# A change to a kernel

A Trainium2 kernel in raw Bass. Each change is traced through the code before it is run; then its result is given, and at the end why.

## The inputs

From the reference program:

~~~python
D_MODEL = 1024
BATCH = 1
SEQ = 256
DEPTH = 2
CHUNK = 64
Q_BLOCK = 128
HEAD_DIM = 64
N_DIFF_HEADS = D_MODEL // (2 * HEAD_DIM)
ROT_DIM = HEAD_DIM // 4
ROPE_THETA = 500000.0
CONV_WIDTH = 31
N_GROUPS = 4
EXPERTS_PER_GROUP = 8
N_EXPERTS = N_GROUPS * EXPERTS_PER_GROUP
EXPERT_TOPK = 2
D_EXPERT = D_MODEL // 2
N_MIXERS = 2
N_A = (DEPTH + 1) // 2
N_B = DEPTH // 2
EPS = 1e-6
kernel_name = "hybrid_diffattn_conformer_hmoe"
_drawn_inputs = setup_inputs
def setup_inputs(seed: int = 0) -> dict:
    key = jax.random.key(seed)
    ks = iter(jax.random.split(key, 40))
    D, DH, F, G, E, NE = D_MODEL, HEAD_DIM, D_EXPERT, N_GROUPS, EXPERTS_PER_GROUP, N_EXPERTS
    def nrm(shape, scale):
        return jax.random.normal(next(ks), shape, jnp.float32) * scale
    def gain(shape):
        return 1.0 + nrm(shape, 0.02)
    return {
        "x": nrm((BATCH, SEQ, D), 1.0),
        "attn_norm": gain((N_A, D)),
        "diff_w_in": nrm((N_A, D, 3 * D), D ** -0.5),
        "diff_q_gain": gain((N_A, DH)),
        "diff_k_gain": gain((N_A, DH)),
        "diff_lambda_q1": nrm((N_A, DH), 0.1),
        "diff_lambda_k1": nrm((N_A, DH), 0.1),
        "diff_lambda_q2": nrm((N_A, DH), 0.1),
        "diff_lambda_k2": nrm((N_A, DH), 0.1),
        "diff_subln": gain((N_A, 2 * DH)),
        "diff_w_out": nrm((N_A, D, D), D ** -0.5),
        "conv_norm": gain((N_B, D)),
        "conv_w_in": nrm((N_B, D, 2 * D), D ** -0.5),
        "conv_b_in": nrm((N_B, 2 * D), 0.02),
        "conv_dw_w": nrm((N_B, CONV_WIDTH, D), CONV_WIDTH ** -0.5),
        "conv_dw_b": nrm((N_B, D), 0.02),
        "conv_ln_g": gain((N_B, D)),
        "conv_ln_b": nrm((N_B, D), 0.02),
        "conv_w_out": nrm((N_B, D, D), D ** -0.5),
        "conv_b_out": nrm((N_B, D), 0.02),
        "ffn_norm": gain((DEPTH, D)),
        "router_group_w": nrm((DEPTH, D, G), D ** -0.5),
        "router_group_b": nrm((DEPTH, G), 0.01),
        "router_expert_w": nrm((DEPTH, G, D, E), D ** -0.5),
        "router_expert_b": nrm((DEPTH, G, E), 0.01),
        "moe_w_gate": nrm((DEPTH, NE, D, F), D ** -0.5),
        "moe_w_up": nrm((DEPTH, NE, D, F), D ** -0.5),
        "moe_w_down": nrm((DEPTH, NE, F, D), F ** -0.5),
    }
def setup_inputs(seed=0):
    import zlib
    import numpy as np
    out = dict(_drawn_inputs(seed))
    spreads = {}
    factors = {'diff_lambda_q1': 8.0,
     'conv_norm': 3.739,
     'conv_b_in': 3.38,
     'conv_ln_g': 3.241,
     'conv_ln_b': 5.036,
     'conv_dw_b': 4.77,
     'conv_b_out': 4.198,
     'router_group_b': 2.736,
     'router_expert_b': 3.315}
    for name, (base, spread) in spreads.items():
        noise = np.random.default_rng([zlib.crc32(name.encode()), seed]).standard_normal(out[name].shape)
        drawn = base * np.exp(spread * noise) if base else spread * noise
        out[name] = __import__('jax').numpy.asarray(drawn.astype(out[name].dtype))
    for name, factor in factors.items():
        out[name] = (out[name] * factor).astype(out[name].dtype)
    return out
~~~

## The kernel

This version passes the check below. Parts that the changes do not touch are left out, as marked.

~~~python
from contextlib import ExitStack
import concourse.bass as bass
from concourse import mybir
P = 128
T = 256
NT = T // P
D = 1024
KC = D // P
BANK = 512
HEADS = 8
DH = 64
ROT = DH // 8
TAPS = 31
GROUPS = 4
PER_GROUP = 8
EXPERTS = GROUPS * PER_GROUP
F = 512
FC = F // P
SLOTS = 64
FRONT = 2
PADDED = EXPERTS + 8
EPS = 1e-6
# ... lines 23 to 29 stand in the diff
MOE_PIECES = 3 * EXPERTS
MOE_BASE = (8, 8 + MOE_PIECES + 6)
CONV_BASE = 8 + MOE_PIECES
C_IDENT, C_BEFORE, C_ONES, C_IOTA, C_REV, C_MASK, C_COS, C_SIN, C_END = (
    0, 128, 256, 384, 448, 480, 864, 880, 896)
PARAM_DMAS = 1 + 2 * 8
PHASES = ("att", "moe0", "conv", "moe1")
def build(nc, x_in, consts_in, p, out):
# ... lines 38 to 41 left out
    AX = mybir.AxisListType.X
    ctx = ExitStack()
    with ctx:
        def sb(name, shape, dt=fp32):
            return ctx.enter_context(nc.sbuf_tensor(name, shape, dt))
        def sem(name):
            return ctx.enter_context(nc.semaphore(name))
# ... lines 49 to 53 left out
        norm_gain = sb("norm_gain", [P, 4, KC])
# ... lines 55 to 59 left out
        psum = ctx.enter_context(nc.psum_tensor("psum", [P, 8, BANK], fp32))
        ident = con[:, C_IDENT:C_IDENT + P]
        before = con[:, C_BEFORE:C_BEFORE + P]
        ones = con[:, C_ONES:C_ONES + P]
        iota = con[:, C_IOTA:C_IOTA + SLOTS]
        rev = con[:, C_REV:C_REV + EXPERTS]
        mask = con[:, C_MASK:C_MASK + 3 * P]
        def carve(spec):
            at, views = 0, {}
            for name, *shape in spec:
                n = 1
                for s in shape:
                    n *= s
                v = scratch[:, at:at + n]
                at += n
                if len(shape) == 2:
                    v = v.rearrange("q (a b) -> q a b", a=shape[0])
                elif len(shape) == 3:
                    v = v.rearrange("q (a b c) -> q a b c", a=shape[0], b=shape[1])
                elif len(shape) == 4:
                    v = v.rearrange("q (a b c d) -> q a b c d", a=shape[0], b=shape[1], c=shape[2])
                views[name] = v
            assert at <= SCRATCH, at
            return views
        att = carve([("qk", NT, 2 * D), ("v", NT, D), ("probs", 2, 2, T),
                     ("pT", 2, P), ("tmp", 4, DH), ("gains", 2, DH), ("subln", P), ("lam", 4, DH)])
        att["sq"] = att["probs"][:, 0].rearrange("q a b -> q (a b)")
        o_rows = h[:].rearrange("q t c k -> q t (c k)")
        oT = hT
        conv = carve([("u", KC, T + TAPS - 1), ("cv", KC, T), ("sig", 2, 2 * T), ("diag", 4, P),
# ... lines 90 to 97 stand in the diff
        ovf = carve([("wg", KC, P), ("wu", KC, P), ("wd", D), ("silu", T), ("hid", T)])
        st, at = {}, 0
        for name, n, cols in (("ss", 2, 0), ("ms", 2, 0), ("rstd", 2, 0), ("qms", 8, 0), ("qrstd", 8, 0),
# ... lines 101 to 104 left out
            st[name] = stat[:, at:at + n] if not cols else stat[:, at:at + n].rearrange("q (a b) -> q a b", b=cols)
            at += n
        arrived = [sem(f"arrived{i}") for i in range(RING)]
        piece_used = sem("piece_used")
# ... lines 109 to 114 stand in the diff
        dve_step = sem("dve_step")
        x_ready = [None] + [sem(f"x_ready_{n}") for n in PHASES[1:]] + [sem("x_final")]
        squares = [sem(f"squares_{n}") for n in PHASES]
        inv_ms = [sem(f"inv_ms_{n}") for n in PHASES]
        rstd_ready = [sem(f"rstd_{n}") for n in PHASES]
        rows_ready = [sem(f"rows_{n}") for n in PHASES]
        rows_turned = [sem(f"rows_turned_{n}") for n in PHASES]
        hT_ready = [sem(f"hT_ready_{n}") for n in PHASES]
        A = {n: sem("att_" + n) for n in (
            "qkv", "qkv_out", "ms", "rstd", "rotated", "turned", "turned_out", "scores", "scores_read", "neg_max",
            "exp", "mixed", "probs_turned", "pT_ready", "pv", "o_ready", "o_ms", "o_rstd", "o_normed", "o_turned",
            "oT_ready", "lam_sum", "lam_exp")}
        C = {n: sem("conv_" + n) for n in (
# ... lines 128 to 138 stand in the diff
            return gate_at(l, e) + 1
        def down_at(l, e):
            return 3 * e + (MOE_BASE[l] + 4) if not (isinstance(e, int) and e == EXPERTS - 1) else MOE_BASE[l] + 95
        @block.sync
        def _(sp):
            def load(place, src, slot=None, lap=None):
                slot = place % RING if slot is None else slot
                if not isinstance(place, int) or place >= RING:
                    sp.wait_ge(piece_used, place - RING + 1)
                sp.dma_start(ring[slot][:], src).then_inc(arrived[slot], 16)
# ... lines 149 to 156 left out
            def load_moe(l):
                base = MOE_BASE[l]
                load(base, up_src(p["moe_w_gate"], l, 0))
                load(base + 1, up_src(p["moe_w_up"], l, 0))
                with sp.Fori(0, 5) as i:
                    for k in range(6):
                        at = base + 2 + 3 * k
                        load(18 * i + at, up_src(p["moe_w_gate"], l, 6 * i + k + 1), at % RING)
                        load(18 * i + at + 1, up_src(p["moe_w_up"], l, 6 * i + k + 1), (at + 1) % RING)
                        load(18 * i + at + 2, down_src(l, 6 * i + k), (at + 2) % RING)
                at = base + 92
                load(at, up_src(p["moe_w_gate"], l, EXPERTS - 1))
                load(at + 1, up_src(p["moe_w_up"], l, EXPERTS - 1))
# ... lines 170 to 176 stand in the diff
            for half in range(2):
                load(ATT_BASE + 6 + half, rows(p["diff_w_out"][0], half))
            load_moe(0)
            for n, c in enumerate((0, 2, 1, 3)):
# ... lines 181 to 184 left out
            sp.wait_ge(x_ready[4], 4)
            for t in range(NT):
                sp.dma_start(out[0, t * P:(t + 1) * P, :], x[:, t, :]).then_inc(out_stored, 16)
            sp.wait_ge(out_stored, 16 * NT)
        def has_arrived(eng, place, slot=None, lap=0):
            eng.wait_ge(arrived[place % RING], 16 * (place // RING + lap + 1))
        @block.tensor
        def _(pe):
# ... lines 193 to 284 left out
            def convolution():
# ... lines 286 to 293 left out
                for n in range(4):
                    has_arrived(pe, CONV_BASE + n)
                    if n == 2:
                        pe.wait_ge(C["params"], 1)
# ... lines 298 to 306 left out
                for i, j in enumerate(PE_CONV):
                    pe.wait_ge(C["u_ready"], j // 2 + 1)
# ... lines 309 to 315 stand in the diff
                pe.wait_ge(C["u_ready"], 4)
                for j in range(KC):
                    mm = pe.matmul(psum[:, 4, 0:T], ones, conv["cv"][:, j, :], start=(j == 0), stop=(j == KC - 1))
# ... lines 319 to 334 left out
            def experts(l):
                m, base = M[l], MOE_BASE[l]
# ... lines 337 to 344 left out
                mm.then_inc(m["logits"], 1)
# ... lines 346 to 349 left out
                pe.wait_ge(m["picked"], 1)
                picked = moe["t32"]
                pe.matmul(psum[:, 5, 0:32], before, picked[:, 0, :], start=True, stop=True)
                pe.matmul(psum[:, 5, 32:64], ones, picked[:, 0, :], start=True, stop=False)
                pe.matmul(psum[:, 5, 32:64], before, picked[:, 1, :], start=False, stop=True)
# ... lines 355 to 364 stand in the diff
                    has_arrived(pe, place, lap=lap)
                    w = ring[place % RING][:].rearrange("q (c f) -> q c f", c=KC)
# ... lines 367 to 373 stand in the diff
                    pe.wait_ge(m["hid"], e + 1)
# ... lines 375 to 387 stand in the diff
                            mm = pe.matmul(psum[hf * SLOTS:(hf + 1) * SLOTS, 5, :],
# ... lines 389 to 450 stand in the diff
                    with pe.Fori(0, EXPERTS) as e:
                        pe.wait_ge(m["ov_added"], 4 * e + 1)
                        for f in range(FC):
# ... lines 454 to 465 left out
                            mm.then_inc(m["ov_freed"], 1)
            pe.wait_ge(consts_loaded, 16)
            attention()
            experts(0)
            convolution()
# ... lines 471 to 484 stand in the diff
                act.dma_start(norm_gain[:, 2 * l + 1, :], p["ffn_norm"][l].rearrange("(q c) -> q c", c=KC)).then_inc(
                    params_loaded, 16)
                act.dma_start(router_w[:, l, :, 0:GROUPS], p["router_group_w"][l].rearrange(
                    "(q c) g -> q c g", c=KC)).then_inc(params_loaded, 16)
                for g in range(GROUPS):
                    at = GROUPS + g * PER_GROUP
                    act.dma_start(router_w[:, l, :, at:at + PER_GROUP], p["router_expert_w"][l, g].rearrange(
                        "(q c) e -> q c e", c=KC)).then_inc(params_loaded, 16)
                act.dma_start(router_b[:, l, 0:GROUPS], p["router_group_b"][l].partition_broadcast(P)).then_inc(
                    params_loaded, 16)
                act.dma_start(router_b[:, l, GROUPS:], p["router_expert_b"][l].rearrange(
                    "g e -> (g e)").partition_broadcast(P)).then_inc(params_loaded, 16)
            def norm(ph):
                for t in range(NT):
# ... lines 499 to 501 left out
                    else:
                        act.wait_ge(x_ready[ph], 2 * (t + 1))
# ... lines 504 to 559 left out
            def convolution():
# ... lines 561 to 565 left out
                taps = p["conv_dw_w"][0].rearrange("w (j k) -> (w j) k", k=P)
                act.dma_start(conv["rows"][0:124, 1:3, :], taps.rearrange("(b r) k -> r b k", b=2)).then_inc(
                    conv_params_loaded, 16)
                act.dma_start(conv["b_out"], p["conv_b_out"][0].partition_broadcast(P)).then_inc(
                    conv_params_loaded, 16)
                norm(2)
                for b in range(4):
                    piece = CONV_BASE + 2 * (b // 2) + 1
                    if b == 0:
                        act.wait_ge(C["params"], 1)
# ... lines 576 to 581 left out
                    for jj in range(2):
                        j = 2 * b + jj
# ... lines 584 to 593 stand in the diff
                nc.scalar.activation(conv["rstd"], conv["mean"], ACT.Sqrt).then_inc(C["rstd"], 1)
                for j in range(KC):
                    act.wait_ge(C["scaled"], j + 1)
                    nc.scalar.activation(conv["sq"][:, j, :], conv["cv"][:, j, :], ACT.Silu,
                                         scale=conv["cols"][:, 24 + j:25 + j],
                                         bias=conv["cols"][:, 32 + j:33 + j]).then_inc(C["act"], 1)
            def experts(l):
                m = M[l]
                norm(2 * l + 1)
                act.wait_ge(m["group_in"], 1)
                nc.scalar.activation(st["ge"], st["ge"], ACT.Exp).then_inc(m["group_exp"], 1)
                act.wait_ge(m["top_in"], 1)
                nc.scalar.activation(st["e2"], st["dm"], ACT.Exp).then_inc(m["top_exp"], 1)
                def silu(e):
                    act.wait_ge(piece_used, up_at(l, e) + 1)
                    nc.scalar.activation(moe["silu"], psum[:, 4, 0:256], ACT.Silu).then_inc(m["silu"], 1)
                def hidden_out(e):
# ... lines 611 to 630 stand in the diff
                    with act.Fori(0, EXPERTS) as e:
                        for f in range(FC):
                            act.wait_ge(m["ov_gu"], FC * e + f + 1)
                            nc.scalar.activation(ovf["silu"], psum[:, 4, 0:T], ACT.Silu).then_inc(m["ov_silu"], 1)
# ... lines 635 to 639 left out
        def _(dve):
            done = [0]
            V = nc.vector
            def link(ins):
                done[0] += 1
                ins.then_inc(dve_step, 1)
                dve.wait_ge(dve_step, done[0])
            def wide(ap, axis, shape):
                return ap.unsqueeze(axis).to_broadcast(shape)
            def norm(ph):
                dve.wait_ge(squares[ph], NT)
                link(V.tensor_scalar(st["ms"], st["ss"], 1.0 / D, EPS, ALU.mult, ALU.add))
                V.reciprocal(st["ms"], st["ms"]).then_inc(inv_ms[ph], 1)
                dve.wait_ge(rstd_ready[ph], 1)
                for t in range(NT):
# ... lines 655 to 661 stand in the diff
                    t, half = r // 2, r % 2
                    dve.wait_ge(rows_turned[ph], r + 1)
                    V.tensor_tensor(hT[:, 4 * half:4 * half + 4, t * P:(t + 1) * P],
                                    psum[:, 4 + r, :].rearrange("q (a b) -> q a b", a=4),
                                    wide(norm_gain[:, ph, 4 * half:4 * half + 4], 2, [P, 4, P]),
                                    ALU.mult).then_inc(hT_ready[ph], 1)
            def attention():
# ... lines 669 to 678 stand in the diff
                    q3 = q.rearrange("q (a b) -> q a b", a=8)
                    dve.wait_ge(A["qkv_out"], n + 1)
                    link(V.tensor_tensor(att["sq"], q, q, ALU.mult))
                    link(V.tensor_reduce(st["qms"], att["sq"].rearrange("q (a b) -> q a b", a=8), AX, ALU.add))
# ... lines 683 to 686 left out
                    link(V.tensor_tensor(q3, q3, wide(att["gains"][:, n // 4, :], 1, [P, 8, DH]), ALU.mult))
# ... lines 688 to 692 left out
                    V.tensor_tensor(a[1], x2, sin, ALU.mult)
                    V.tensor_tensor(a[2], x2, cos, ALU.mult)
# ... lines 695 to 700 stand in the diff
                def biggest(u):
                    t, b = u // HEADS, u % 2
# ... lines 703 to 707 left out
                    V.scalar_tensor_tensor(out=pr, in0=psum[:, 2 * b:2 * b + 2, 0:nk], scalar=DH ** -0.5,
                                           in1=wide(mask[:, t * P:t * P + nk], 1, [P, 2, nk]), op0=ALU.mult,
                                           op1=ALU.add).then_inc(A["scores_read"], 1)
# ... lines 711 to 746 left out
                for t in range(NT):
                    for n in range(2):
                        cols = slice(n * 512, (n + 1) * 512)
                        V.tensor_tensor(x[:, t, cols], x[:, t, cols], psum[:, 2 * t + n, :], ALU.add).then_inc(
                            x_ready[1], 1)
            def convolution():
# ... lines 753 to 755 left out
                V.tensor_copy(conv["cols"], psum[:, 4, 0:40])
                V.tensor_copy(conv["taps"].rearrange("q a b -> q (a b)"), psum[:, 4, 40:288]).then_inc(C["params"], 1)
# ... lines 758 to 760 left out
                def glu(b):
# ... lines 762 to 767 left out
                    for jj in range(2):
                        j = 2 * b + jj
                        ins = V.scalar_tensor_tensor(
# ... lines 771 to 773 left out
                    ins.then_inc(C["u_ready"], 1)
                    dve.wait_ge(C["u_ready"], b + 1)
                def taps(tiles):
                    for tap in range(TAPS):
                        for j in tiles:
                            src = conv["u"][:, j, tap:tap + T]
                            if tap == 0:
                                ins = V.tensor_scalar(conv["cv"][:, j, :], src, conv["taps"][:, 0, j:j + 1],
                                                      conv["cols"][:, 16 + j:17 + j], ALU.mult, ALU.add)
                            else:
                                ins = V.scalar_tensor_tensor(
                                    out=conv["cv"][:, j, :], in0=src, scalar=conv["taps"][:, tap, j:j + 1],
                                    in1=conv["cv"][:, j, :], op0=ALU.mult, op1=ALU.add)
                        link(ins)
                glu(0)
                glu(1)
                dve.wait_ge(C["pads"], 1)
# ... lines 791 to 797 stand in the diff
                V.tensor_tensor(conv["cv"], conv["cv"], wide(conv["mean"], 1, [P, KC, T]), ALU.subtract).then_inc(
                    C["centred"], 1)
# ... lines 800 to 802 left out
                V.reciprocal(conv["mean"], conv["mean"]).then_inc(C["inv"], 1)
                dve.wait_ge(C["rstd"], 1)
                for j in range(KC):
                    V.tensor_tensor(conv["cv"][:, j, :], conv["cv"][:, j, :], conv["rstd"], ALU.mult).then_inc(
                        C["scaled"], 1)
                dve.wait_ge(piece_used, CONV_BASE + 6)
                for t in range(NT):
                    for n in range(2):
                        cols = slice(n * 512, (n + 1) * 512)
                        V.tensor_tensor(x[:, t, cols], x[:, t, cols], psum[:, 2 * t + n, :], ALU.add).then_inc(
                            x_ready[3], 1)
            def route(l):
                m = M[l]
                lg, ml, one, two, t32 = (moe[n] for n in ("logit", "ml", "one", "two", "t32"))
                dve.wait_ge(m["logits"], 1)
# ... lines 818 to 820 left out
                link(V.tensor_reduce(st["mx"], gl, AX, ALU.max))
# ... lines 822 to 826 left out
                link(V.tensor_reduce(st["mx"], st["pick"], AX, ALU.max))
# ... lines 828 to 830 left out
                link(V.tensor_reduce(st["gp"], st["ge"], AX, ALU.add))
# ... lines 832 to 840 left out
                    link(V.tensor_reduce(st["mx"], chosen, AX, ALU.max))
                    link(V.tensor_tensor(chosen, rev32, wide(st["mx"], 2, [P, NT, EXPERTS]), ALU.is_equal))
# ... lines 843 to 846 left out
                V.tensor_tensor(t32, one, two, ALU.add).then_inc(m["picked"], 1)
                V.memset(moe["posm"], -1.0)
                link(V.memset(moe["comb"], 0.0))
                dve.wait_ge(m["top_exp"], 1)
                link(V.tensor_scalar(st["m1"], st["e2"], 1.0, None, ALU.add))
                link(V.reciprocal(st["m1"], st["m1"]))
                link(V.tensor_tensor(st["m1"], st["m1"], st["gp"], ALU.mult))
                link(V.tensor_tensor(st["m2"], st["m1"], st["e2"], ALU.mult))
                link(V.tensor_tensor(one, one, wide(st["m1"], 2, [P, NT, EXPERTS]), ALU.mult))
                link(V.tensor_tensor(two, two, wide(st["m2"], 2, [P, NT, EXPERTS]), ALU.mult))
                comb = moe["comb"][:, :, FRONT:FRONT + EXPERTS]
                posm = moe["posm"][:, :, FRONT:FRONT + EXPERTS]
                link(V.tensor_tensor(comb, one, two, ALU.add))
                dve.wait_ge(m["pos"], 1)
                dve.wait_ge(m["picked"], 1)
# ... lines 862 to 864 left out
                link(V.tensor_reduce(st["mx"][:, 0:1], psum[:, 5, 64:96], AX, ALU.max))
                V.tensor_copy(flag_i[:, l:l + 1], st["mx"][:, 0:1]).then_inc(m["flag"], 1)
                link(V.tensor_scalar(two, posm, float(SLOTS), None, ALU.is_ge))
                link(V.tensor_tensor(moe["late"], two, comb, ALU.mult))
            def experts(l):
                m = M[l]
                norm(2 * l + 1)
# ... lines 872 to 929 stand in the diff
                        ins = V.tensor_tensor(x[:, t, cols], x[:, t, cols], psum[:, 2 * hf + t, :], ALU.add)
# ... lines 931 to 938 stand in the diff
                            V.tensor_tensor(ovf["hid"], ovf["silu"], psum[:, 5, 0:T], ALU.mult).then_inc(m["ov_hid"], 1)
                        dve.wait_ge(m["ov_freed"], FC * e + (FC + 1))
                        dve.wait_ge(m["ov_added"], 4 * e + 1)
                        for t in range(NT):
                            for n in range(2):
                                cols = slice(n * 512, (n + 1) * 512)
# ... lines 945 to 951 stand in the diff
            experts(1)
        @block.gpsimd
        def _(pool):
            def overflow(l):
                m = M[l]
                pool.wait_ge(m["flag"], 1)
                late = pool.value_load(flag_i[0:1, l:l + 1], min_val=0, max_val=T)
                with pool.If(late > SLOTS):
                    with pool.Fori(0, EXPERTS) as e:
                        for f in range(FC):
                            pool.wait_ge(m["ov_freed"], FC * e + (f + 1))
                            cols = slice(f * P, (f + 1) * P)
                            for w, dst in (("moe_w_gate", "wg"), ("moe_w_up", "wu")):
                                pool.dma_start(ovf[dst], p[w][l, bass.ds(e, 1), :, cols].rearrange(
                                    "o (q c) f -> q (o c) f", c=KC)).then_inc(m["ov_loaded"], 16)
# ... lines 967 to 980 stand in the diff
           "conv_dw_b", "conv_ln_g", "conv_ln_b", "conv_w_out", "conv_b_out", "ffn_norm", "router_group_w",
           "router_group_b", "router_expert_w", "router_expert_b", "moe_w_gate", "moe_w_up", "moe_w_down"]
# ... lines 983 to 1013 left out
~~~

## The check

Each version is built for the chip and then run in the instruction-level simulator with its race detector on. The run must end, and the outputs must be finite and agree with the reference within bounds. A version can fail by a data race, a semaphore race, a deadlock, NaN or inf, wrong values, a read of memory that it has not written, or a refusal by the build. The simulator fills memory that was never written with NaN and refuses most reads of bytes that still belong to an earlier tile.

## Change 1, to the kernel above

~~~diff
--- before.py
+++ after.py
@@ -23,7 +23,7 @@
 LAMBDA_INIT = 0.2
 BIG = 1e30
 TRIO = 3
-PE_CONV = (5, 6, 7)
+PE_CONV = (4, 5, 6, 7)
 SCRATCH = 8200
 RING = 9
 ATT_BASE = 0
@@ -90,8 +90,8 @@
                       ("cols", 40), ("taps", TAPS, KC), ("mean", T), ("rstd", T),
                       ("rows", 3, P), ("b_out", D)])
         conv["sq"] = h[:].rearrange("q t c k -> q (t c k)").rearrange("q (a b) -> q a b", a=KC)
-        moe = carve([("xg", 2, KC, TRIO * SLOTS), ("sel", 2, NT, TRIO, SLOTS), ("selw", 2, NT, TRIO, P),
-                     ("silu", T), ("hid", T), ("hidT", 2, P), ("combT", T), ("outs", BANK),
+        moe = carve([("xg", KC, 2, TRIO * SLOTS), ("sel", NT, 2, TRIO * SLOTS), ("selw", NT, 2, SLOTS),
+                     ("silu", T), ("hid", T), ("hidT", 2, P), ("combT", T), ("outs", D),
                      ("logit", NT, 36), ("ml", NT, EXPERTS), ("one", NT, EXPERTS), ("two", NT, EXPERTS),
                      ("t32", NT, EXPERTS), ("posm", NT, PADDED), ("comb", NT, PADDED),
                      ("late", NT, EXPERTS), ("zero", BANK)])
@@ -109,6 +109,7 @@
         x_loaded = sem("x_loaded")
         consts_loaded = sem("consts_loaded")
         att_params_loaded = sem("att_params_loaded")
+        lambda_params_loaded = sem("lambda_params_loaded")
         params_loaded = sem("params_loaded")
         conv_params_loaded = sem("conv_params_loaded")
         out_stored = sem("out_stored")
@@ -128,11 +129,13 @@
             "params_turned", "params", "pads", "glu", "sig", "u_ready", "diag", "diag_used",
             "pe_conv_out", "dve_conv", "sum", "centred", "squared", "var", "inv", "rstd", "scaled", "act")}
         M = [{n: sem(f"moe{l}_" + n) for n in (
-            "logits", "group_in", "group_exp", "top_in", "top_exp", "picked", "pos", "sel", "selw", "flag",
+            "logits", "group_in", "group_exp", "top_in", "top_exp", "picked", "pos", "sel", "pair", "selw", "flag", "first_gathered", "first_dve", "first_act",
             "gathered", "xg", "silu", "hid", "hid_turned", "hidT", "comb_turned", "combT", "outs",
             "combined", "zero", "ov_loaded", "ov_freed", "ov_gu", "ov_silu", "ov_hid", "ov_down",
             "ov_added")} for l in range(2)]
         block = ctx.enter_context(nc.Block())
+        def first_rows(c):
+            return moe["xg"][:, c].rearrange("q a b -> q (a b)")[:, 128:384]
         def gate_at(l, e):
             return MOE_BASE[l] if isinstance(e, int) and e == 0 else 3 * e + (MOE_BASE[l] - 1)
         def up_at(l, e):
@@ -170,7 +173,11 @@
                 load(at + 2, down_src(l, EXPERTS - 2))
                 load(at + 3, down_src(l, EXPERTS - 1))
             sp.dma_start(x[:], x_in[0].rearrange("(t p) d -> p t d", p=P)).then_inc(x_loaded, 16)
+            sp.dma_start(norm_gain[:, 0, :], p["attn_norm"].rearrange("o (q c) -> q (o c)", c=KC)).then_inc(
+                att_params_loaded, 16)
             sp.dma_start(con[:], consts_in).then_inc(consts_loaded, 16)
+            for n, name in enumerate(("diff_q_gain", "diff_k_gain")):
+                sp.dma_start(att["gains"][:, n, :], p[name][0].partition_broadcast(P)).then_inc(att_params_loaded, 16)
             w = p["diff_w_in"][0]
             for n in range(6):
                 load(ATT_BASE + n, columns(w, n))
@@ -309,7 +316,7 @@
                     for tap in range(TAPS):
                         n = i * TAPS + tap
                         pe.wait_ge(C["diag"], n + 1)
-                        pe.matmul(psum[:, 1 + i, 0:T], conv["diag"][:, n % 4, :], conv["u"][:, j, tap:tap + T],
+                        pe.matmul(psum[:, i, 0:T], conv["diag"][:, n % 4, :], conv["u"][:, j, tap:tap + T],
                                   start=(tap == 0), stop=(tap == TAPS - 1)).then_inc(C["diag_used"], 1)
                 pe.wait_ge(C["dve_conv"], 1)
                 pe.wait_ge(C["pe_conv_out"], len(PE_CONV))
@@ -355,10 +362,9 @@
                 pe.matmul(psum[:, 5, 64:96], ones, picked[:, 0, :], start=True, stop=False)
                 pe.matmul(psum[:, 5, 64:96], ones, picked[:, 1, :], start=False, stop=True).then_inc(m["pos"], 1)
                 def gather(q, buf, c):
-                    if not isinstance(q, int) or 8 * q + c > 0:
-                        pe.wait_ge(m["xg"], 8 * q + c)
+                    pe.wait_ge(m["xg"], 8 * q + (c - 15))
                     for t in range(NT):
-                        mm = pe.matmul(psum[:, 7, 0:TRIO * SLOTS], h[:, t, c, :], moe["sel"][:, buf, t, :, :],
+                        mm = pe.matmul(psum[:, 7, 0:TRIO * SLOTS], h[:, t, c, :], moe["sel"][:, t, buf, :],
                                        start=(t == 0), stop=(t == NT - 1))
                     mm.then_inc(m["gathered"], 1)
                 def up(place, lap, buf, j, bankcol):
@@ -367,7 +373,7 @@
                     for c in range(KC):
                         for hf in range(2):
                             mm = pe.matmul(psum[hf * SLOTS:(hf + 1) * SLOTS, 4, bankcol:bankcol + 256],
-                                           moe["xg"][:, buf, c, j * SLOTS:(j + 1) * SLOTS],
+                                           moe["xg"][:, c, buf, j * SLOTS:(j + 1) * SLOTS],
                                            w[:, c, hf * 256:(hf + 1) * 256], start=(c == 0), stop=(c == KC - 1))
                     mm.then_inc(piece_used, 1)
                 def turn_hidden(e):
@@ -375,13 +381,18 @@
                     for j in range(2):
                         mm = pe.transpose(psum[:, 6, j * P:(j + 1) * P], moe["hid"][:, j * P:(j + 1) * P], ident)
                     mm.then_inc(m["hid_turned"], 1)
-                def turn_combine(e, buf, j):
+                def turn_combine(pair):
+                    pe.wait_ge(m["selw"], pair + 1)
+                    pe.wait_ge(m["hidT"], 2 * pair + 2)
+                    for t in range(NT):
+                        mm = pe.transpose(psum[:, 6, 256 + t * P:256 + (t + 1) * P],
+                                          moe["selw"][:, t].rearrange("q a b -> q (a b)"), ident)
+                    mm.then_inc(m["comb_turned"], 1)
+                def down(e, odd, place, lap):
+                    has_arrived(pe, place, lap=lap)
                     pe.wait_ge(m["hidT"], e + 1)
-                    for t in range(NT):
-                        mm = pe.transpose(psum[:, 6, 256 + t * P:256 + (t + 1) * P], moe["selw"][:, buf, t, j, :], ident)
-                    mm.then_inc(m["comb_turned"], 1)
-                def down(e, place, lap):
-                    has_arrived(pe, place, lap=lap)
+                    if odd:
+                        pe.wait_ge(m["outs"], 2 * e)
                     w = ring[place % RING][:].rearrange("q (c f) -> q c f", c=FC)
                     for f in range(FC):
                         for hf in range(2):
@@ -389,62 +400,62 @@
                                            moe["hidT"][:, f % 2, (f // 2) * SLOTS:(f // 2 + 1) * SLOTS],
                                            w[:, f, hf * 512:(hf + 1) * 512], start=(f == 0), stop=(f == FC - 1))
                     mm.then_inc(piece_used, 1)
-                def combine(e, last=False):
-                    pe.wait_ge(m["combT"], e + 1)
-                    pe.wait_ge(m["outs"], e + 1)
+                def combine(pair, last=False):
+                    pe.wait_ge(m["combT"], pair + 1)
+                    pe.wait_ge(m["outs"], 4 * pair + 4)
                     for t in range(NT):
                         for hf in range(2):
-                            mm = pe.matmul(psum[:, 2 * hf + t, :], moe["combT"][hf * SLOTS:(hf + 1) * SLOTS, t * P:(t + 1) * P],
-                                           moe["outs"][hf * SLOTS:(hf + 1) * SLOTS, :], start=False, stop=last,
+                            mm = pe.matmul(psum[:, 2 * hf + t, :], moe["combT"][:, t * P:(t + 1) * P],
+                                           moe["outs"][:, hf * 512:(hf + 1) * 512], start=False, stop=last,
                                            skip_group_check=True)
                     mm.then_inc(m["combined"], 1)
-                def step(e, base_at, lap, q, k):
-                    buf, j = (q_parity(k) + 1) % 2, k % TRIO
+                def step(i, k):
+                    e, q, buf, j = 6 * i + (k + 1), 2 * i + (1 + k // TRIO), (1 + k // TRIO) % 2, k % TRIO
+                    at, lap = base + 2 + 3 * k, 2 * i
                     if j == 0:
-                        pe.wait_ge(m["xg"], 8 * q + 8)
+                        pe.wait_ge(m["xg"], 8 * q - 7)
+                        pe.wait_ge(m["sel"], q + 2)
                     pe.wait_ge(m["hid"], e)
-                    up(base_at, lap, buf, j, 0)
-                    if j == 0:
-                        pe.wait_ge(m["sel"], q + 2)
+                    up(at, lap, buf, j, 0)
                     gather(q + 1, 1 - buf, 3 * j)
                     turn_hidden(e - 1)
-                    up(base_at + 1, lap, buf, j, 256)
+                    up(at + 1, lap, buf, j, 256)
                     gather(q + 1, 1 - buf, 3 * j + 1)
-                    prev_buf, prev_j = (buf, j - 1) if j else (1 - buf, TRIO - 1)
-                    if j == 1:
-                        pe.wait_ge(m["selw"], q + 1)
-                    turn_combine(e - 1, prev_buf, prev_j)
-                    down(e - 1, base_at + 2, lap)
+                    odd, pair = k % 2 == 1, 3 * i + k // 2
+                    if odd:
+                        turn_combine(pair)
+                    down(e - 1, odd, at + 2, lap)
                     if 3 * j + 2 < KC:
                         gather(q + 1, 1 - buf, 3 * j + 2)
-                    combine(e - 1)
-                def q_parity(k):
-                    return 1 if k < TRIO else 0
-                for q in range(2):
-                    pe.wait_ge(m["sel"], q + 1)
-                    for c in range(KC):
-                        gather(q, (q + 1) % 2, c)
-                pe.wait_ge(m["xg"], 8)
-                up(base, 0, 1, 2, 0)
-                up(base + 1, 0, 1, 2, 256)
-                pe.wait_ge(m["selw"], 1)
+                    if odd:
+                        combine(pair)
+                pe.wait_ge(m["sel"], 2)
+                for c in range(KC):
+                    if c >= 4:
+                        pe.wait_ge(m["first_dve" if c % 2 == 0 else "first_act"], c // 2 - 1)
+                    for t in range(NT):
+                        mm = pe.matmul(psum[:, 4 + c % 4, 0:256], h[:, t, c, :],
+                                       moe["sel"][:, t].rearrange("q a b -> q (a b)")[:, 128:384], start=(t == 0),
+                                       stop=(t == NT - 1))
+                    mm.then_inc(m["first_gathered"], 1)
+                pe.wait_ge(m["first_act"], 3)
+                pe.wait_ge(m["xg"], 1)
+                up(base, 0, 0, 2, 0)
+                up(base + 1, 0, 0, 2, 256)
                 with pe.Fori(0, 5) as i:
                     for k in range(6):
-                        step(6 * i + (k + 1), base + 2 + 3 * k, 2 * i, 2 * i + 1 + k // TRIO, k)
+                        step(i, k)
                 e, at = EXPERTS - 1, base + 92
-                pe.wait_ge(m["xg"], 8 * 12)
+                pe.wait_ge(m["xg"], 8 * 11 - 7)
                 pe.wait_ge(m["hid"], e)
-                up(at, 0, 0, 0, 0)
+                up(at, 0, 1, 0, 0)
                 turn_hidden(e - 1)
-                up(at + 1, 0, 0, 0, 256)
-                turn_combine(e - 1, 1, 2)
-                down(e - 1, at + 2, 0)
-                combine(e - 1)
+                up(at + 1, 0, 1, 0, 256)
+                down(e - 1, False, at + 2, 0)
                 turn_hidden(e)
-                pe.wait_ge(m["selw"], 12)
-                turn_combine(e, 0, 0)
-                down(e, at + 3, 0)
-                combine(e, last=True)
+                turn_combine(EXPERTS // 2 - 1)
+                down(e, True, at + 3, 0)
+                combine(EXPERTS // 2 - 1, last=True)
                 pe.wait_ge(m["flag"], 1)
                 late = pe.value_load(flag_i[0:1, l:l + 1], min_val=0, max_val=T)
                 with pe.If(late > SLOTS):
@@ -471,14 +482,10 @@
             experts(1)
         @block.scalar
         def _(act):
-            act.dma_start(norm_gain[:, 0, :], p["attn_norm"].rearrange("o (q c) -> q (o c)", c=KC)).then_inc(
-                att_params_loaded, 16)
-            for n, name in enumerate(("diff_q_gain", "diff_k_gain")):
-                act.dma_start(att["gains"][:, n, :], p[name][0].partition_broadcast(P)).then_inc(att_params_loaded, 16)
-            act.dma_start(att["subln"], p["diff_subln"][0].partition_broadcast(P)).then_inc(att_params_loaded, 16)
+            act.dma_start(att["subln"], p["diff_subln"][0].partition_broadcast(P)).then_inc(lambda_params_loaded, 16)
             for n, name in enumerate(("q1", "k1", "q2", "k2")):
                 act.dma_start(att["lam"][:, n, :], p["diff_lambda_" + name][0].partition_broadcast(P)).then_inc(
-                    att_params_loaded, 16)
+                    lambda_params_loaded, 16)
             act.dma_start(norm_gain[:, 2, :], p["conv_norm"].rearrange("o (q c) -> q (o c)", c=KC)).then_inc(
                 params_loaded, 16)
             for l in range(2):
@@ -584,10 +591,22 @@
                         nc.scalar.activation(conv["sig"][:, b % 2, jj * T:(jj + 1) * T],
                                              psum[:, 4 * (b // 2) + 2 + b % 2, jj * T:(jj + 1) * T], ACT.Sigmoid,
                                              bias=conv["cols"][:, 8 + j:9 + j]).then_inc(C["sig"], 1)
+                def diagonals(i, j):
+                    for tap in range(TAPS):
+                        n = i * TAPS + tap
+                        if n >= 4:
+                            act.wait_ge(C["diag_used"], n - 3)
+                        nc.scalar.activation(conv["diag"][:, n % 4, :], ident, ACT.Copy,
+                                             scale=conv["taps"][:, tap, j:j + 1]).then_inc(C["diag"], 1)
+                def taps_out(i, j):
+                    act.wait_ge(C["diag_used"], (i + 1) * TAPS)
+                    nc.scalar.activation(conv["cv"][:, j, :], psum[:, i, 0:T], ACT.Identity,
+                                         bias=conv["cols"][:, 16 + j:17 + j]).then_inc(C["pe_conv_out"], 1)
                 for i, j in enumerate(PE_CONV):
-                    act.wait_ge(C["diag_used"], (i + 1) * TAPS)
-                    nc.scalar.activation(conv["cv"][:, j, :], psum[:, 1 + i, 0:T], ACT.Identity,
-                                         bias=conv["cols"][:, 16 + j:17 + j]).then_inc(C["pe_conv_out"], 1)
+                    diagonals(i, j)
+                    if i >= 1:
+                        taps_out(i - 1, PE_CONV[i - 1])
+                taps_out(len(PE_CONV) - 1, PE_CONV[-1])
                 act.wait_ge(C["centred"], 1)
                 nc.scalar.activation(conv["sq"], conv["cv"], ACT.Square).then_inc(C["squared"], 1)
                 act.wait_ge(C["inv"], 1)
@@ -611,20 +630,26 @@
                     act.wait_ge(m["hid_turned"], e + 1)
                     nc.scalar.activation(moe["hidT"].rearrange("q a b -> q (a b)"), psum[:, 6, 0:256],
                                          ACT.Copy).then_inc(m["hidT"], 1)
-                def down_out(e):
+                def down_out(e, odd):
                     act.wait_ge(piece_used, down_at(l, e) + 1)
-                    nc.scalar.activation(moe["outs"], psum[:, 5, :], ACT.Copy).then_inc(m["outs"], 1)
+                    for hf in range(2):
+                        nc.scalar.activation(moe["outs"][odd * SLOTS:(odd + 1) * SLOTS, hf * 512:(hf + 1) * 512],
+                                             psum[hf * SLOTS:(hf + 1) * SLOTS, 5, :], ACT.Copy).then_inc(m["outs"], 1)
+                for c in range(1, 7, 2):
+                    act.wait_ge(m["first_gathered"], c + 1)
+                    nc.scalar.activation(first_rows(c), psum[:, 4 + c % 4, 0:256], ACT.Copy,
+                                         scale=norm_gain[:, 2 * l + 1, c:c + 1]).then_inc(m["first_act"], 1)
                 silu(0)
                 with act.Fori(0, 5) as i:
                     for k in range(6):
                         hidden_out(6 * i + k)
                         silu(6 * i + (k + 1))
-                        down_out(6 * i + k)
+                        down_out(6 * i + k, k % 2)
                 hidden_out(EXPERTS - 2)
                 silu(EXPERTS - 1)
-                down_out(EXPERTS - 2)
+                down_out(EXPERTS - 2, 0)
                 hidden_out(EXPERTS - 1)
-                down_out(EXPERTS - 1)
+                down_out(EXPERTS - 1, 1)
                 act.wait_ge(m["flag"], 1)
                 late = act.value_load(flag_i[0:1, l:l + 1], min_val=0, max_val=T)
                 with act.If(late > SLOTS):
@@ -655,7 +680,7 @@
                     V.tensor_scalar(h[:, t].rearrange("q c k -> q k c"), x[:, t, :].rearrange("q (k c) -> q k c", c=KC),
                                     st["rstd"][:, t:t + 1], None, ALU.mult).then_inc(rows_ready[ph], 1)
                 if ph == 0:
-                    dve.wait_ge(att_params_loaded, 16 * 8)
+                    dve.wait_ge(att_params_loaded, 16 * 3)
                 if ph == 1:
                     dve.wait_ge(params_loaded, 16 * PARAM_DMAS)
                 for r in range(4):
@@ -669,10 +694,6 @@
                 norm(0)
                 tmp = att["tmp"]
                 dve.wait_ge(consts_loaded, 16)
-                for c in range(2):
-                    link(V.tensor_tensor(tmp[:, c, :], att["lam"][:, 2 * c, :], att["lam"][:, 2 * c + 1, :], ALU.mult))
-                V.tensor_reduce(st["lam_s"], tmp[:, 0:2, :], AX, ALU.add).then_inc(A["lam_sum"], 1)
-                dve.wait_ge(A["lam_sum"], 1)
                 for n in range(8):
                     t = n % 2
                     q = att["qk"][:, t, (n // 2) * 512:(n // 2 + 1) * 512]
@@ -695,6 +716,11 @@
                     link(V.tensor_tensor(a[3], x1, sin, ALU.mult))
                     V.tensor_tensor(x1, a[0], a[1], ALU.subtract)
                     V.tensor_tensor(x2, a[2], a[3], ALU.add).then_inc(A["rotated"], 1)
+                dve.wait_ge(A["rotated"], 8)
+                dve.wait_ge(lambda_params_loaded, 16 * 5)
+                for c in range(2):
+                    link(V.tensor_tensor(tmp[:, c, :], att["lam"][:, 2 * c, :], att["lam"][:, 2 * c + 1, :], ALU.mult))
+                V.tensor_reduce(st["lam_s"], tmp[:, 0:2, :], AX, ALU.add).then_inc(A["lam_sum"], 1)
                 dve.wait_ge(A["lam_exp"], 1)
                 link(V.tensor_tensor(st["neglam"], st["lam_e"][:, 1:2], st["lam_e"][:, 0:1], ALU.subtract))
                 link(V.tensor_scalar(st["neglam"], st["neglam"], -LAMBDA_INIT, None, ALU.add))
@@ -791,7 +817,7 @@
                 taps((0, 1))
                 glu(2)
                 glu(3)
-                taps((2, 3, 4))
+                taps((2, 3))
                 V.memset(st["mx"], 0.0).then_inc(C["dve_conv"], 1)
                 dve.wait_ge(C["sum"], 1)
                 link(V.tensor_scalar(conv["mean"], psum[:, 4, 0:T], 1.0 / D, None, ALU.mult))
@@ -872,58 +898,56 @@
                 V.memset(moe["zero"], 0.0).then_inc(m["zero"], 1)
                 route(l)
                 def select(q, buf):
-                    place = moe["posm"][:, :, bass.ds(TRIO * q, TRIO)]
-                    for t in range(NT):
-                        ins = V.tensor_tensor(moe["sel"][:, buf, t], wide(iota, 1, [P, TRIO, SLOTS]),
-                                              wide(place[:, t], 2, [P, TRIO, SLOTS]), ALU.is_equal)
-                    ins.then_inc(m["sel"], 1)
-                def select_weighted(q, buf):
-                    dve.wait_ge(m["sel"], q + 1)
-                    weight = moe["comb"][:, :, bass.ds(TRIO * q, TRIO)]
-                    for t in range(NT):
-                        for twice in range(2):
-                            ins = V.tensor_tensor(moe["selw"][:, buf, t, :, twice * SLOTS:(twice + 1) * SLOTS],
-                                                  moe["sel"][:, buf, t], wide(weight[:, t], 2, [P, TRIO, SLOTS]),
-                                                  ALU.mult)
-                    ins.then_inc(m["selw"], 1)
+                    V.tensor_tensor(moe["sel"][:, :, buf, :].rearrange("q t (a b) -> q t a b", a=TRIO),
+                                    iota.unsqueeze(1).unsqueeze(1).to_broadcast([P, NT, TRIO, SLOTS]),
+                                    wide(moe["posm"][:, :, bass.ds(TRIO * q, TRIO)], 3, [P, NT, TRIO, SLOTS]),
+                                    ALU.is_equal).then_inc(m["sel"], 1)
+                def select_weighted(pair, at):
+                    V.tensor_tensor(moe["selw"], iota.unsqueeze(1).unsqueeze(1).to_broadcast([P, NT, 2, SLOTS]),
+                                    wide(moe["posm"][:, :, bass.ds(at, 2)], 3, [P, NT, 2, SLOTS]),
+                                    ALU.is_equal).then_inc(m["pair"], 1)
+                    dve.wait_ge(m["pair"], pair + 1)
+                    V.tensor_tensor(moe["selw"], moe["selw"],
+                                    wide(moe["comb"][:, :, bass.ds(at, 2)], 3, [P, NT, 2, SLOTS]),
+                                    ALU.mult).then_inc(m["selw"], 1)
                 def rows_in(q, buf, c):
-                    dve.wait_ge(m["gathered"], 8 * q + c + 1)
-                    V.tensor_scalar(moe["xg"][:, buf, c, :], psum[:, 7, 0:TRIO * SLOTS],
+                    dve.wait_ge(m["gathered"], 8 * q + (c - 15))
+                    V.tensor_scalar(moe["xg"][:, c, buf, :], psum[:, 7, 0:TRIO * SLOTS],
                                     norm_gain[:, 2 * l + 1, c:c + 1], None, ALU.mult).then_inc(m["xg"], 1)
                 def hidden(e):
                     dve.wait_ge(m["silu"], e + 1)
                     V.tensor_tensor(moe["hid"], moe["silu"], psum[:, 4, 256:512], ALU.mult).then_inc(m["hid"], 1)
-                def combine_in(e):
-                    dve.wait_ge(m["comb_turned"], e + 1)
+                def combine_in(pair):
+                    dve.wait_ge(m["comb_turned"], pair + 1)
                     V.tensor_copy(moe["combT"], psum[:, 6, 256:512]).then_inc(m["combT"], 1)
                 for q in range(2):
-                    select(q, (q + 1) % 2)
-                    select_weighted(q, (q + 1) % 2)
-                for c in range(KC):
-                    rows_in(0, 1, c)
-                select(2, 1)
-                for c in range(KC):
-                    rows_in(1, 0, c)
+                    select(q, q)
+                for c in (0, 2, 4, 6, 7):
+                    dve.wait_ge(m["first_gathered"], c + 1)
+                    V.tensor_scalar(first_rows(c), psum[:, 4 + c % 4, 0:256], norm_gain[:, 2 * l + 1, c:c + 1], None,
+                                    ALU.mult).then_inc(m["first_dve" if c < 7 else "xg"], 1)
+                select(2, 0)
                 hidden(0)
                 with dve.Fori(0, 5) as i:
                     for k in range(6):
                         j = k % TRIO
                         q = 2 * i + (1 + k // TRIO)
-                        buf = k // TRIO
+                        buf = (1 + k // TRIO) % 2
                         rows_in(q + 1, 1 - buf, 3 * j)
                         hidden(6 * i + (k + 1))
                         rows_in(q + 1, 1 - buf, 3 * j + 1)
-                        combine_in(6 * i + k)
+                        if k % 2 == 0:
+                            select_weighted(3 * i + k // 2, 6 * i + (k + FRONT))
+                        else:
+                            combine_in(3 * i + k // 2)
                         if 3 * j + 2 < KC:
                             rows_in(q + 1, 1 - buf, 3 * j + 2)
-                        if j == 0:
-                            select_weighted(q + 1, 1 - buf)
                         if j == TRIO - 1:
                             select(q + 2, buf)
                 hidden(EXPERTS - 1)
-                combine_in(EXPERTS - 2)
-                combine_in(EXPERTS - 1)
-                dve.wait_ge(m["combined"], EXPERTS)
+                select_weighted(EXPERTS // 2 - 1, EXPERTS - 2 + FRONT)
+                combine_in(EXPERTS // 2 - 1)
+                dve.wait_ge(m["combined"], EXPERTS // 2)
                 for t in range(NT):
                     for hf in range(2):
                         cols = slice(hf * 512, (hf + 1) * 512)
@@ -931,8 +955,8 @@
                 link(ins)
                 late = dve.value_load(flag_i[0:1, l:l + 1], min_val=0, max_val=T)
                 with dve.If(late > SLOTS):
-                    V.memset(st["mx"], 0.0).then_inc(m["ov_freed"], 1)
-                    V.memset(st["mx"], 0.0).then_inc(m["ov_added"], 1)
+                    V.memset(st["m1"], 0.0).then_inc(m["ov_freed"], 1)
+                    V.memset(st["m2"], 0.0).then_inc(m["ov_added"], 1)
                     with dve.Fori(0, EXPERTS) as e:
                         for f in range(FC):
                             dve.wait_ge(m["ov_silu"], FC * e + f + 1)
@@ -945,7 +969,7 @@
                                 V.scalar_tensor_tensor(out=x[:, t, cols], in0=psum[:, 2 * t + n, :],
                                                        scalar=moe["late"][:, t, bass.ds(e, 1)], in1=x[:, t, cols],
                                                        op0=ALU.mult, op1=ALU.add).then_inc(m["ov_added"], 1)
-                V.memset(st["mx"], 0.0).then_inc(x_ready[2 * l + 2], 4)
+                V.memset(st["gp"], 0.0).then_inc(x_ready[2 * l + 2], 4)
             attention()
             experts(0)
             convolution()
@@ -967,14 +991,6 @@
                             pool.dma_start(ovf["wd"], p["moe_w_down"][l, bass.ds(e, 1), cols, :].rearrange(
                                 "o q f -> q (o f)")).then_inc(m["ov_loaded"], 16)
             overflow(0)
-            pool.wait_ge(C["params"], 1)
-            for i, j in enumerate(PE_CONV):
-                for tap in range(TAPS):
-                    n = i * TAPS + tap
-                    if n >= 4:
-                        pool.wait_ge(C["diag_used"], n - 3)
-                    nc.gpsimd.tensor_scalar(conv["diag"][:, n % 4, :], ident, conv["taps"][:, tap, j:j + 1], None,
-                                            ALU.mult).then_inc(C["diag"], 1)
             overflow(1)
 _PARAMS = ["attn_norm", "diff_w_in", "diff_q_gain", "diff_k_gain", "diff_lambda_q1", "diff_lambda_k1", "diff_lambda_q2",
            "diff_lambda_k2", "diff_subln", "diff_w_out", "conv_norm", "conv_w_in", "conv_b_in", "conv_dw_w",
~~~

### Trace

1. Hunks in order.
- PE_CONV gains tile 4.
- `moe` is re-carved: xg [KC,2,192], sel [NT,2,192], selw [NT,2,64], outs D.
- New semaphores: lambda_params_loaded, pair, first_gathered, first_dve, first_act. New helper `first_rows`.
- sync takes over norm_gain 0 and the gains loads; act keeps subln and lam under a new semaphore.
- PE: tap matmuls go to bank i, the gather counts are re-based, combine works per expert pair, and the first gather uses banks 4 to 7.
- ACT: `diagonals`, `taps_out`, `down_out` in halves, odd `first_rows`.
- DVE: waits 16*3 on att_params_loaded, lambda work after the rotation loop, taps (2, 3), select and select_weighted rewritten, memsets retargeted.
- pool: the diagonal loop is removed.

2. Space. xg 3072, sel 768, selw 256, silu+hid+hidT+combT 1024, outs 1024 give 6144. logit 72, four of 64, posm and comb 160, late 64, zero 512 give 7208, under 8200. The semaphores come to roughly 150, under the 256 on the core that the Trainium skill's overview gives, of which some are reserved.

3. Parameter loads. att_params_loaded now has three increments of 16 and DVE waits 48, the full total. lambda_params_loaded has 1+4 DMAs and DVE waits 80. That wait precedes the lam reads and, on DVE, any later subln read.

4. Does the moved lambda work race or block? tmp holds the rotation products; `dve.wait_ge(A["rotated"], 8)` precedes its reuse, and rotated gets one increment per n, eight in all. ACT's lam_exp sits in left-out lines. If ACT waited on lam_sum ahead of qkv_out, the attention would hang. DVE already asked for lam_exp only after the loop, so the printed lines show no cycle; this remains an unseen line.

5. Convolution banks. Tile 4 now writes bank 0. `pe.wait_ge(C["u_ready"], j // 2 + 1)` is 3 for j=4, so glu(0) and glu(1) have finished, and the sigmoid reads of banks 2 and 3 fed them. Sum uses bank 4, after pe_conv_out reaches 4. The output projection follows in PE order. Bank 0 is free.

6. Diagonals on ACT. n=4 waits diag_used 1, so matmul 0 has read slot 0. n=30 waits 27; PE reaches that with no help from taps_out. taps_out(0) waits 31 after diagonals(1) is issued; PE's tile 1 needs only diag and u_ready, so no cycle forms. The last, n=123, waits 120. The removed `pool.wait_ge(C["params"], 1)` has its ACT counterpart at b == 0. C["diag"] has one incrementer. Activation Copy with a [128,1] scale is a legal ACTIVATE, since scale may be a per-partition pointer. Pool then goes straight to overflow(1), which waits for its own flag.

7. taps((2, 3)) leaves tiles 4 to 7 to ACT. DVE centring follows sum, and sum follows both dve_conv and pe_conv_out.

8. First gather. q=0 covers places 0..2, where expert 0 is place 2, j=2. Flattened columns 128:384 are buf 0 j=2 plus all of buf 1, which is q=1. PE waits sel 2. c=4 reuses bank 4 and waits first_dve 1 (c=0 read); c=5 waits first_act 1 (c=1); c=6 waits first_dve 2 (c=2); c=7 waits first_act 2 (c=3). DVE's c=7 increments xg; `first_act` 3 and xg 1 precede `up`. DVE is FIFO, so xg 1 follows c=6 as well. Could bank 5 still be read from route? Route's reductions of bank 5 are linked before select, and sel gates PE.

9. sel reuse. select(2, 0) overwrites buf 0 after DVE has waited first_gathered 8, so the PE reads are complete. The views are [P,2,3,64] on all three operands: three free dimensions each.

10. Re-based counts. rows_in(q,c) for q from 2 is xg increment number 2+8(q-2)+c. gather(2,0) waits 1, gather(2,1) waits 2, and gather(11,7) waits 80: all rows before it. rows_in waits 8q+c-15: (2,0) waits gathered 1. Step j=0 waits 8q-7: q=1 gives 1, q=2 gives 9, q=11 gives 81 = 1+80. sel q+2: q=1 gives 3, supplied by select(2,0); q=2 gives 4, from select(3,1) at k=2. The last select is q=12, places 36..38 of 40.

11. xg overwrite. rows_in(2,0,0) writes buf 0; its gather was issued after expert 0's ups, and the Trainium skill's TensorE page says matmuls complete in program order. Closed.

12. Pair combine. select_weighted(3i+k//2, 6i+k+2): i=0,k=0 takes places 2,3 (experts 0,1); the tail takes 32,33 (30,31). The pair wait separates compare from multiply. selw is overwritten only after combine_in of the prior pair waited comb_turned. Transposed rows are a*64+slot, matching outs rows odd*64.

13. down_out reads psum partitions 64..127 into rows 0..63 for some halves. Starts 0 and 64 are quadrant-aligned, and the input and output carry separate start addresses. Does bank 5 get overwritten early? Odd e waits outs 2e: e=1 waits 2, e=31 waits 62. Even e follows combine(pair) waiting 4*pair+4: e=2 follows outs 4. Outs rows 0:64 are rewritten only after the next down, itself after combine in PE order.

14. Bank 6. turn_combine waits hidT 2*pair+2, so ACT's hidden_out read is over before the right half is written. The next turn_hidden follows combine, which waits combT, so DVE's read is over too. In an even step down waits hidT before anything else touches bank 6.

15. Loop order for a cycle. k=0: PE gate, gather c0, turn_hidden(0), up, gather c1, down(0), gather c2. DVE: rows c0, hidden(1), rows c1, select_weighted(0), rows c2. ACT: hidden_out(0), silu(1), down_out(0). k=1: PE gathers c3, c4, turn_combine(0), down(1), gather c5, combine(0); DVE rows c3, hidden(2), rows c4, combine_in(0), rows c5; ACT hidden_out(1), silu(2), down_out(1). Each wait meets an earlier increment. k=5 yields combine(2), then select for the next q. Tail: down(30), turn_hidden(31), turn_combine(15) with selw 16, down(31), combine(15). DVE waits combined 16: exact.

16. Memsets into m1, m2 and gp touch DVE-only columns after route; x_ready still gets 4 after the linked add.

17. Weighing. No printed line gives a fault. The riskiest new access is the first gather's reuse of banks 4 to 7 by three engines; `pe.wait_ge(m["first_dve" if c % 2 == 0 else "first_act"], c // 2 - 1)` closes it. The residual doubt is ACT's unseen position for lam_exp. The forecast is a pass.

Verdict before the run: it passes the check (chance of passing: 82 in 100).

### Result

The version passed the check.

## Why change 1 passed

A near version failed with a data race:

~~~text
PsumBankConflict: PSUM bank conflict (core 0): PE WRITE(psum) and the earlier Activation READ(psum) both use PSUM bank 6, partitions 0-31, and nothing orders them: the earlier instruction is Activation instruction #154 and engine PE is only synchronized with Activation instructions through #151.
Prior Instruction I-3076 : ACT Activation wait:S[moe0_hid_turned]>=R[Activation_tmp_3073] out=[dt.float32@scratch_set+4608:[[8200, 128], [1, 256]]] in=[dt.float32@psum_set+3072:[[4096, 128], [1, 256]], 0, 1, 0] func=ActivationFunctionType.Copy  update:S[moe0_hidT]++1
[cut]
~~~

From that version to this one:

~~~diff
--- before.py
+++ after.py
@@ -384,4 +384,5 @@
                 def turn_combine(pair):
                     pe.wait_ge(m["selw"], pair + 1)
+                    pe.wait_ge(m["hidT"], 2 * pair + 2)
                     for t in range(NT):
                         mm = pe.transpose(psum[:, 6, 256 + t * P:256 + (t + 1) * P],
~~~

The risky place is PSUM bank 6, which two halves of the expert step share. ACT's `hidden_out` reads `psum[:, 6, 0:256]`. PE's `turn_combine` writes columns 256 to 511 of the same bank.

The columns are disjoint, but the order must hold for the whole bank. The Trainium skill's PSUM page says two engines on one bank and quadrant collide even at disjoint columns, and the message blames bank 6, partitions 0-31.

Before the change `turn_combine` had its own `pe.wait_ge(m["hidT"], e + 1)`. The change puts that wait in `down`, which runs after `turn_combine`. So the pair form needs `pe.wait_ge(m["hidT"], 2 * pair + 2)`. In an odd step, pair is 3i + k//2, so 2*pair + 1 equals 6i + k, the expert whose hidden rows ACT is reading. Its read is the increment that makes `hidT` 2*pair + 2.

The near version lacks only this line. Its message names an ACT Copy from psum offset 3072 (6 × 512), 256 wide, that increments `moe0_hidT`: `hidden_out`. PE was synchronized only through #151, and the read is #154. In the ACT loop the three before it are likely `silu` and the two `down_out` halves; PE's wait on `hid` covers that `silu`. The PE writer is likely `turn_combine`, since the excerpt does not print it.

The trace in hindsight. The forecast was right. Step 14 decided it: "turn_combine waits hidT 2*pair+2, so ACT's hidden_out read is over before the right half is written", and the near version's message confirms that this wait is needed. Step 17 instead named the first gather's reuse of banks 4 to 7 as the riskiest access; the pass reports no conflict there, and no failing run shown tests whether its waits are needed.

Step 4 rested on ACT's unprinted `lam_exp` position; the pass shows that it does not hang in the simulator. Step 5's "Bank 0 is free" rested partly on the left-out reads inside `glu`; the pass reports no conflict there. How a chip behaves was not run.

To carry over. When a wait moves from one PE helper to a later one, or work is regrouped in pairs, check each PSUM bank that another engine still reads, disjoint columns included, and recount the wait that stands before the PE write.
